# Rescheduling of the up-projection quads, their operand stores and the down-projection operand splits

A Trainium2 kernel in Tile, reviewed for correctness before it was run.

## The reference

~~~python
import math
import jax, jax.numpy as jnp
from jax import lax
import numpy as np
D_MODEL = 1024
BATCH = 1
SEQ = 1024
DEPTH = 1
N_META = 16
BLOCK = 128
META_PAD = BLOCK - N_META
RET_HEADS = 4
RET_DK = D_MODEL // 8
RET_DV = D_MODEL // 4
DIFF_HEADS = 8
DIFF_HD = D_MODEL // 16
DIFF_VD = 2 * DIFF_HD
CONV_WIDTH = D_MODEL
CONV_K = 3
N_BRANCH = 3
BRANCH_W = D_MODEL
D_FF = 4 * D_MODEL
EPS = 1e-6
NEG_INF = -1e30
IN_WIDTHS = (RET_HEADS * RET_DK, RET_HEADS * RET_DK, RET_HEADS * RET_DV, RET_HEADS * RET_DV,
             2 * DIFF_HEADS * DIFF_HD, 2 * DIFF_HEADS * DIFF_HD, DIFF_HEADS * DIFF_VD,
             CONV_WIDTH, CONV_WIDTH, CONV_WIDTH, N_BRANCH * D_MODEL)
D_IN = sum(IN_WIDTHS)
kernel_name = "hybrid_retention_diffattn_shortconv_block"
def rms_norm(x, w):
    xf = x.astype(jnp.float32)
    y = xf * lax.rsqrt(jnp.mean(xf * xf, axis=-1, keepdims=True) + EPS)
    return (y * w.astype(jnp.float32)).astype(x.dtype)
def head_layer_norm(y):
    yf = y.astype(jnp.float32)
    mu = jnp.mean(yf, axis=-1, keepdims=True)
    var = jnp.mean(jnp.square(yf - mu), axis=-1, keepdims=True)
    return ((yf - mu) * lax.rsqrt(var + EPS)).astype(y.dtype)
def pad_front(t, n):
    return jnp.pad(t, [(0, 0), (n, 0)] + [(0, 0)] * (t.ndim - 2))
def column_bounds():
    bounds, start = [], 0
    for w in IN_WIDTHS:
        bounds.append((start, start + w))
        start += w
    return bounds
def retention(q, k, v):
    b = q.shape[0]
    dt = q.dtype
    k = k * (RET_DK ** -0.5)
    q, k, v = (pad_front(t, META_PAD) for t in (q, k, v))
    nc = q.shape[1] // BLOCK
    def chunks(t):
        return t.reshape(b, nc, BLOCK, RET_HEADS, t.shape[-1]).transpose(1, 0, 3, 2, 4)
    log_g = jnp.log1p(-jnp.exp2(-5.0 - jnp.arange(RET_HEADS, dtype=jnp.float32)))
    i = jnp.arange(BLOCK, dtype=jnp.float32)
    dist = i[:, None] - i[None, :]
    intra = jnp.where(dist >= 0, jnp.exp(log_g[:, None, None] * jnp.maximum(dist, 0.0)), 0.0).astype(dt)
    q_decay = jnp.exp(log_g[:, None] * (i + 1.0)).astype(dt)
    k_decay = jnp.exp(log_g[:, None] * (BLOCK - 1.0 - i)).astype(dt)
    s_decay = jnp.exp(log_g * BLOCK).astype(dt)
    def step(state, qkv):
        qc, kc, vc = qkv
        scores = jnp.einsum('bhid,bhjd->bhij', qc, kc) * intra
        out = (jnp.einsum('bhij,bhjv->bhiv', scores, vc)
               + jnp.einsum('bhid,bhdv->bhiv', qc * q_decay[:, :, None], state))
        state = state * s_decay[:, None, None] + jnp.einsum('bhjd,bhjv->bhdv', kc * k_decay[:, :, None], vc)
        return state, out
    s0 = jnp.zeros((b, RET_HEADS, RET_DK, RET_DV), dt)
    _, out = lax.scan(step, s0, (chunks(q), chunks(k), chunks(v)))
    out = out.transpose(1, 0, 3, 2, 4).reshape(b, nc * BLOCK, RET_HEADS, RET_DV)
    return out[:, META_PAD:]
def diff_attention(q, k, v, lam, subln_w, lam_init):
    b = q.shape[0]
    q, k, v = (pad_front(t, META_PAD) for t in (q, k, v))
    p = q.shape[1]
    nb = p // BLOCK
    kt = k.transpose(0, 2, 3, 1, 4)
    vt = v.transpose(0, 2, 1, 3)
    qb = q.reshape(b, nb, BLOCK, DIFF_HEADS, 2, DIFF_HD).transpose(1, 0, 3, 4, 2, 5)
    slopes = jnp.exp2(-8.0 / DIFF_HEADS * (jnp.arange(DIFF_HEADS, dtype=jnp.float32) + 1.0))
    kpos = jnp.arange(p)
    scale = DIFF_HD ** -0.5
    def block(args):
        qblk, bi = args
        qpos = bi * BLOCK + jnp.arange(BLOCK)
        dist = (qpos[:, None] - kpos[None, :]).astype(jnp.float32)
        valid = (dist >= 0) & (kpos[None, :] >= META_PAD)
        logits = (jnp.einsum('bhmqd,bhmkd->bhmqk', qblk, kt, preferred_element_type=jnp.float32) * scale
                  - slopes[:, None, None, None] * dist)
        probs = jax.nn.softmax(jnp.where(valid, logits, NEG_INF), axis=-1)
        attn = probs[:, :, 0] - lam * probs[:, :, 1]
        return jnp.einsum('bhqk,bhkv->bhqv', attn.astype(vt.dtype), vt)
    out = lax.map(block, (qb, jnp.arange(nb)))
    out = out.transpose(1, 0, 3, 2, 4).reshape(b, p, DIFF_HEADS, DIFF_VD)[:, META_PAD:]
    return rms_norm(out, subln_w) * (1.0 - lam_init)
def short_conv(u, w):
    return lax.conv_general_dilated(
        u, w[:, None, :].astype(u.dtype), window_strides=(1,), padding=[(CONV_K - 1, 0)],
        dimension_numbers=('NWC', 'WIO', 'NWC'), feature_group_count=u.shape[-1])
def hybrid_layer(x, layer, norm1_w, w_in, conv_w, lam_vecs, subln_w, w_branch, w_out, norm2_w, w_up, w_down):
    b, l, _ = x.shape
    h = rms_norm(x, norm1_w)
    (rq, rk, rv, rg, dq, dk, dv, cb, cc, cx, gates) = [h @ w_in[:, s:e] for s, e in column_bounds()]
    ret = retention(rq.reshape(b, l, RET_HEADS, RET_DK), rk.reshape(b, l, RET_HEADS, RET_DK),
                    rv.reshape(b, l, RET_HEADS, RET_DV))
    ret = head_layer_norm(ret).reshape(b, l, BRANCH_W) * jax.nn.silu(rg)
    lam_init = 0.8 - 0.6 * math.exp(-0.3 * layer)
    lv = lam_vecs.astype(jnp.float32)
    lam = jnp.exp(jnp.sum(lv[0] * lv[1])) - jnp.exp(jnp.sum(lv[2] * lv[3])) + lam_init
    diff = diff_attention(dq.reshape(b, l, DIFF_HEADS, 2, DIFF_HD), dk.reshape(b, l, DIFF_HEADS, 2, DIFF_HD),
                          dv.reshape(b, l, DIFF_HEADS, DIFF_VD), lam, subln_w, lam_init).reshape(b, l, BRANCH_W)
    conv = cb * short_conv(cc * cx, conv_w)
    g = jax.nn.sigmoid(gates.astype(jnp.float32)).astype(x.dtype).reshape(b, l, N_BRANCH, D_MODEL)
    merged = (g[:, :, 0] * (ret @ w_branch[0]) + g[:, :, 1] * (diff @ w_branch[1])
              + g[:, :, 2] * (conv @ w_branch[2]))
    x = x + merged @ w_out
    u = jnp.square(jax.nn.relu(rms_norm(x, norm2_w) @ w_up))
    return x + u @ w_down
def setup_inputs(seed: int = 0) -> dict:
    key = jax.random.key(seed)
    ks = jax.random.split(key, 13)
    nrm = jax.random.normal
    f32 = jnp.float32
    return {
        "x": nrm(ks[0], (BATCH, SEQ, D_MODEL), f32),
        "meta_tokens": nrm(ks[1], (N_META, D_MODEL), f32),
        "norm1_w": 1.0 + 0.02 * nrm(ks[2], (DEPTH, D_MODEL), f32),
        "w_in": nrm(ks[3], (DEPTH, D_MODEL, D_IN), f32) * D_MODEL ** -0.5,
        "conv_w": nrm(ks[4], (DEPTH, CONV_K, CONV_WIDTH), f32) * CONV_K ** -0.5,
        "diff_lambda": 0.1 * nrm(ks[5], (DEPTH, 4, DIFF_HD), f32),
        "diff_subln_w": 1.0 + 0.02 * nrm(ks[6], (DEPTH, DIFF_VD), f32),
        "w_branch": nrm(ks[7], (DEPTH, N_BRANCH, BRANCH_W, D_MODEL), f32) * BRANCH_W ** -0.5,
        "w_out": nrm(ks[8], (DEPTH, D_MODEL, D_MODEL), f32) * D_MODEL ** -0.5,
        "norm2_w": 1.0 + 0.02 * nrm(ks[9], (DEPTH, D_MODEL), f32),
        "w_up": nrm(ks[10], (DEPTH, D_MODEL, D_FF), f32) * D_MODEL ** -0.5,
        "w_down": nrm(ks[11], (DEPTH, D_FF, D_MODEL), f32) * D_FF ** -0.5,
        "final_norm_w": 1.0 + 0.02 * nrm(ks[12], (D_MODEL,), f32),
    }
def reference(x, meta_tokens, norm1_w, w_in, conv_w, diff_lambda, diff_subln_w, w_branch, w_out,
              norm2_w, w_up, w_down, final_norm_w):
    b = x.shape[0]
    meta = jnp.broadcast_to(meta_tokens.astype(x.dtype)[None], (b, N_META, D_MODEL))
    h = jnp.concatenate([meta, x], axis=1)
    for layer in range(DEPTH):
        h = hybrid_layer(h, layer, norm1_w[layer], w_in[layer], conv_w[layer], diff_lambda[layer],
                         diff_subln_w[layer], w_branch[layer], w_out[layer], norm2_w[layer],
                         w_up[layer], w_down[layer])
    return rms_norm(h[:, N_META:], final_norm_w)
_drawn_inputs = setup_inputs
def setup_inputs(seed=0):
    import zlib
    import numpy as np
    out = dict(_drawn_inputs(seed))
    spreads = {}
    factors = {'diff_subln_w': 7.148, 'norm2_w': 3.545, 'final_norm_w': 2.875}
    for name, (base, spread) in spreads.items():
        noise = np.random.default_rng([zlib.crc32(name.encode()), seed]).standard_normal(out[name].shape)
        drawn = base * np.exp(spread * noise) if base else spread * noise
        out[name] = __import__('jax').numpy.asarray(drawn.astype(out[name].dtype))
    for name, factor in factors.items():
        out[name] = (out[name] * factor).astype(out[name].dtype)
    return out
~~~

## The kernel before

This version passed the check below.

Parts that the change does not touch are left out, as marked.

~~~python
import math
from contextlib import ExitStack, nullcontext
import numpy as np
import concourse.bacc as bacc
import concourse.bass as bass
import concourse.tile as tile
from concourse import mybir
from concourse._compat import with_exitstack
from concourse.bass_utils import run_bass_kernel_spmd
F32 = mybir.dt.float32
F32R = mybir.dt.float32r
I32 = mybir.dt.int32
AF = mybir.ActivationFunctionType
ALU = mybir.AluOpType
P = 128
D = 1024
SEQ = 1024
META = 16
T = SEQ + META
KT = D // P
FF = 4 * D
EPS = 1e-6
NEG = -1e30
LAM_INIT = 0.8 - 0.6 * math.exp(-0.3 * 0)
RH = 4
DH = 8
G_RQ, G_RK, G_RV, G_RG = 0, 4, 8, 16
G_DQ, G_DK, G_DV = 24, 32, 40
G_CB, G_CC, G_CX, G_GATE = 48, 56, 64, 72
CH_ALL = ((0, 348), (348, 346), (694, 346))
CH_TOK = ((META, 512), (META + 512, 512))
CH_CONV = ((META - 2, 342), (META + 340, 342), (META + 682, 342))
V_N1, V_N2, V_FN, V_CONV, V_SUB = 0, 8, 16, 24, 48
R_GK, R_KD, R_KM, R_S, R_S2 = 0, 4, 8, 12, 16
C_Z, C_ID, C_MASK, C_RT = 0, T, T + P, T + 2 * P
C_W = T + 2 * P + 20
SLOTS = {"H": 16, "A": 6, "Q": 4, "B": 4, "S": 2, "C": 8, "t2": 7, "R": 1}
PSB = {"mm": 3, "s": 2, "t": 2, "o": 1}
TCK = dict(schedule_with_timeline_sim=True)
TURNS = ("mm", "s", "t", "mm", "s", "t", "mm")
LOE = (0, 1)
SQP = (2,)
SQL = 0
VL = 2
HP = 0
LAG = 1
POOLF = ((1, 2, 3, 5, 6, 7), (1, 3, 5, 7), (1, 5))
TAIL = ((0, 512), (512, 256), (768, 256))
ATT_WAITS = (0, 0, 1, 1, 1, 2, 2, 2, 1, 1, 2, 2)
RET_WAITS = (2, 1, 2, 1, 2, 1, 2, 1, 2)
def split_cols(n):
    k = max(1, -(-n // 512))
    out, c = [], 0
    for i in range(k):
# ... lines 55 to 58 left out
        c += w
    return out
@with_exitstack
def trunk_kernel(ctx: ExitStack, tc, x, w_in, w_branch, w_out, w_up, w_down, w_down2, w_down3, vecs, lam_in, consts, y):
    nc = tc.nc
    PSUM = bass.MemoryType.PSUM
    mixers, gates = ExitStack(), ExitStack()
    cp = ctx.enter_context(tc.tile_pool(name="cp", bufs=1, side="left"))
    sm = mixers.enter_context(tc.tile_pool(name="sm", bufs=6, side="left"))
    ap = mixers.enter_context(tc.tile_pool(name="ap", bufs=1, side="left"))
    sp = mixers.enter_context(tc.tile_pool(name="sp", bufs=1, side="left"))
    xp = gates.enter_context(tc.tile_pool(name="xp", bufs=1, side="right"))
    wp = gates.enter_context(tc.tile_pool(name="wp", bufs=3, side="right"))
    ps = gates.enter_context(tc.tile_pool(name="ps", bufs=1, space=PSUM))
    dp = ctx.enter_context(tc.tile_pool(name="dp", bufs=1, space=bass.MemoryType.DRAM))
    uid = [0]
    def slot(tag, shape, dt=F32):
        uid[0] += 1
        return (xp if tag in ("H", "R", "t2") else sp).tile(shape, dt, tag=tag, bufs=SLOTS[tag], name=f"{tag}{uid[0]}")
    def bank(tag):
        uid[0] += 1
        return ps.tile([P, 512], F32, tag=tag, bufs=PSB[tag], name=f"p{tag}{uid[0]}")
    def small(shape, tag, dt=F32, bufs=4):
        uid[0] += 1
        return sm.tile(shape, dt, tag=tag, bufs=bufs, name=f"{tag}{uid[0]}")
    def dram(shape):
        uid[0] += 1
        return dp.tile(shape, F32, tag=f"d{uid[0]}", name=f"d{uid[0]}")
    v = nc.vector
    a = nc.scalar
    def f32(ap):
        return ap.bitcast(F32)
    cst = ap.tile([P, C_W], F32, name="cst")
    vec = cp.tile([P, 49], F32, name="vec")
    onesr = cp.tile([P, P], F32R, name="onesr")
    epst = cp.tile([P, 1], F32, name="epst")
    wsub = cp.tile([P, 1], F32, name="wsub")
    nlam = cp.tile([P, 1], F32, name="nlam")
    ma = [ap.tile([96, 256], F32R, name=f"ma{i}") for i in range(1)]
    vm = [ap.tile([96, P], F32R, name=f"vm{i}") for i in range(2)]
# ... lines 99 to 101 left out
    def rt(col, h, n=P):
        return cst[0:n, C_RT + col + h:C_RT + col + h + 1]
    with tc.high_priority():
        a.preload_act_table_set("natural_log_exp_and_others")
# ... lines 106 to 113 left out
    HW = D // 2
    last_load = [None]
    def weights(src, tag=None, lo_eng=nc.gpsimd):
        out = []
        with tc.high_priority():
            for z in range(2):
                uid[0] += 1
                raw = wp.tile([P, HW], F32, tag="raw", name=f"raw{uid[0]}")
                last_load[0] = nc.sync.dma_start(out=raw, in_=src[:, z * HW:(z + 1) * HW])
                if tag is None:
                    hi = wp.tile([P, HW], F32R, tag="whi", name=f"whi{uid[0]}")
                    lo = wp.tile([P, HW], F32R, tag="wlo", name=f"wlo{uid[0]}")
# ... lines 126 to 129 left out
                out.append((hi, lo))
        return out
    def kstep(pt, wt, xs, i, c0, w, start, stop):
        hi, lo = wt[i // 4]
# ... lines 134 to 137 left out
        nc.tensor.matmul(pt, lhsT=lo[:, s], rhs=xh[:, c0:c0 + w], start=False, stop=stop)
    turns = ["mm"]
    spin = [0]
    def next_bank():
        spin[0] += 1
        return bank(turns[spin[0] % len(turns)])
    def gemm(wt, xs, c0, w):
        pt = next_bank()[:, 0:w]
        n = len(xs)
        for i in range(n):
            kstep(pt, wt, xs, i, c0, w, i == 0, i == n - 1)
        return pt
    def gemm2(wt, xs):
        pts = [next_bank() for _ in range(2)]
        n = len(xs)
        for i in range(n):
            for j in range(2):
                kstep(pts[j], wt, xs, i, j * 512, 512, i == 0, i == n - 1)
        return pts
    def rstd_from(ssq, n, r, u):
        a.activation(out=r, in_=ssq, func=AF.Ln, scale=1.0 / n, bias=epst)
# ... lines 159 to 161 left out
        v.scalar_tensor_tensor(out=r, in0=u, scalar=1.5, in1=r, op0=ALU.add, op1=ALU.mult)
        return r
    def split_scaled(src, scale, hi, lo):
        a.activation(out=hi, in_=src, func=AF.Copy, scale=scale)
# ... lines 166 to 171 left out
    H = [(slot("H", [P, T], F32R), slot("H", [P, T], F32R)) for _ in range(KT)]
    R = slot("R", [P, T])
    def first_groups(g0, g1):
# ... lines 175 to 182 left out
        def step(j, i):
            for (c0, w), pt in zip(CH_ALL, pts[j]):
                kstep(pt[:, 0:w], wts[j], H, i, c0, w, i == 0, i == KT - 1)
        def squares(k):
# ... lines 187 to 196 left out
        for k in range(KT - SQL, KT):
            squares(k)
        for (c0, w), tag in zip(CH_ALL, ("o", "t", "o")):
            c = slice(c0, c0 + w)
            ssq = bank(tag)[:, 0:w]
            v.tensor_tensor(out=xr[0][:, c], in0=xr[0][:, c], in1=xr[KT - 1][:, c], op=ALU.add)
            nc.tensor.matmul(ssq, lhsT=ones, rhs=xr[0][:, c], start=True, stop=True)
            with tc.high_priority() if HP > 1 else nullcontext():
                rstd_from(ssq, D, R[:, c], slot("t2", [P, w]))
        for k in range(KT - VL, KT):
            step(1, k)
        return [[pt[:, 0:w] for (c0, w), pt in zip(CH_ALL, pp)] for pp in pts]
    def scaled(out, pt, c0, w):
        v.tensor_tensor(out=out, in0=pt, in1=R[:, c0:c0 + w], op=ALU.mult)
    def lambdas():
        lamt = slot("t2", [P, 320])
        nc.sync.dma_start(out=lamt[:, 0:256], in_=lam_in)
        lp = lamt[:, 256:320]
# ... lines 215 to 244 left out
    def diff_dense(h, out):
# ... lines 246 to 254 left out
        kk1 = slot("A", [P, T], F32R)
        for (c0, w), pt in zip(CH_ALL, kp):
            c = slice(c0, c0 + w)
            kt = slot("t2", [P, w])
            with tc.high_priority() if h == 0 and HP else nullcontext():
                scaled(kt, pt, c0, w)
# ... lines 261 to 268 left out
        vf = slot("B", [P, T])
        for (c0, w), pt in zip(CH_ALL, vp):
            scaled(vf[:, c0:c0 + w], pt, c0, w)
            yield
# ... lines 273 to 277 left out
        for c0, w in CH_TOK:
            pt = gemm(wt, H, c0, w)
            c = slice(c0 - META, c0 - META + w)
            qt = slot("t2", [P, w])
            v.scalar_tensor_tensor(out=qt, in0=pt, scalar=qs, in1=R[:, c0:c0 + w], op0=ALU.mult, op1=ALU.mult)
            a.copy(out=q0[0:64, c], in_=qt[0:64])
# ... lines 284 to 293 left out
    def diff_attn(h, ops):
# ... lines 295 to 298 left out
        def logits(b, m, st):
# ... lines 300 to 323 left out
            a.activation(out=pt, in_=pt, func=AF.Exp, scale=slope, bias=nb, accum_out=st[:, m:m + 1])
            return pt
        def combine(p0, p1, st):
            rs = small([P, 2], "rs")
# ... lines 328 to 330 left out
        def values(g, att):
# ... lines 332 to 337 left out
            for p in range(g + 1):
                tp = bank("t")
                ah = slot("t2", [P, 512], F32R)
                al = slot("t2", [P, 512], F32R)
                z = P if p == g else 0
                if z:
# ... lines 344 to 361 left out
        def subnorm(g):
            oc = o32[:, g * 256:(g + 1) * 256]
            wk = slot("t2", [P, 2, 256])
            sq = slot("t2", [P, 2, 256], F32R)
            a.activation(out=wk[:, 0], in_=oc, func=AF.Square)
            split(wk[:, 0], sq[:, 0], sq[:, 1])
# ... lines 368 to 420 left out
    def ret_dense(h, out):
# ... lines 422 to 434 left out
        def turn(z, vf):
# ... lines 436 to 438 left out
            if h == 0 and z == 0:
                mv = slot("t2", [META, P])
                a.copy(out=mv, in_=tp[0:META, 0:P])
                late.append(lambda: meta_stack(ma[0][:, 0:P], mv, True))
# ... lines 443 to 460 left out
    def ret_gate(h, yt):
        for z in range(2):
            wt = weights(w_in[G_RG + 2 * h + z])
            for c0, w in CH_TOK:
                pt = gemm(wt, H, c0, w)
                yc = yt[z][:, c0 - META:c0 - META + w]
                gt = slot("t2", [P, w])
                sg = slot("t2", [P, w])
                scaled(gt, pt, c0, w)
                a.activation(out=sg, in_=gt, func=AF.Sigmoid)
# ... lines 471 to 479 left out
    def ret_core(h, ops, yt):
# ... lines 481 to 497 left out
        for half in range(2):
            sps = bank("s")
            for i in range(4):
                c = half * 4 + i
                nc.tensor.matmul(sps[:, i * P:(i + 1) * P], lhsT=k32[:, META + c * P:META + (c + 1) * P],
                                 rhs=q32[:, c * P:(c + 1) * P], start=True, stop=True)
            ptf = slot("t2", [P, 4, P])
            v.scalar_tensor_tensor(out=ptf, in0=sps.rearrange("p (c i) -> p c i", i=P), scalar=rt(R_GK, h),
                                   in1=mask.unsqueeze(1).broadcast_to([P, 4, P]), op0=ALU.mult, op1=ALU.mult)
# ... lines 507 to 511 left out
        nc.tensor.matmul(up, lhsT=vm[h % 2], rhs=ma[0], start=True, stop=True)
        st = slot("t2", [P, 256])
        a.copy(out=st, in_=up)
        sh = slot("S", [P, 2, 256], F32R)
# ... lines 516 to 525 left out
        for c in range(8):
# ... lines 527 to 532 left out
            if c < 7:
                up = bank("s")[:, 0:256]
                mm3(up, (kth[:, cs], ktl[:, cs]), vc, True, True)
                nst = slot("t2", [P, 256])
                v.scalar_tensor_tensor(out=nst, in0=st, scalar=sdec, in1=up, op0=ALU.mult, op1=ALU.add)
                nsh = slot("S", [P, 2, 256], F32R)
# ... lines 539 to 543 left out
            if c % 2 == 1:
                bs = small([P, 2, 6], "bs")
                mv = small([P, 2, 2], "mv")
                ysb = slot("t2", [P, 2, 256])
                a.copy(out=ysb, in_=yp.rearrange("p (c v) -> p c v", v=256))
                for j in range(2):
# ... lines 550 to 606 left out
    pa = ctx.enter_context(tc.tile_pool(name="pa", side="left", **reuse))
    mp = ctx.enter_context(tc.tile_pool(name="mp", side="left", **reuse))
    RING = {"raw": 10, "w": 5, "t": 6, "g": 3, "k": 2, "X": 16}
    def half(i):
        return slice(i * 512, (i + 1) * 512)
    def temp(tag, shape, dt=F32):
        uid[0] += 1
        return (mp if tag in ("raw", "w") else mq).tile(shape, dt, tag=tag, bufs=RING[tag], name=f"{tag}{uid[0]}")
    def opnd(first, shape):
        uid[0] += 1
        pool, n = (pa, 8) if first else (pb, 6)
        return pool.tile(shape, F32R, tag="op", bufs=n, name=f"op{uid[0]}")
    ORDER = ("B11", "B21", "T1", "B22", "T2", "T3", "T4")
    PLAIN = {"B11": (0, 0), "B21": (1, 0), "B22": (1, 1)}
    BR = ((2, cT), (1, dT), (0, rT))
    GD = {br: dram([P, KT, SEQ]) for br, _ in BR}
    READY = ORDER[:5]
    TD = {br: {n: dram([P, 2, 4, 512] if n in READY else [P, 4, 512]) for n in ORDER} for br, _ in BR}
    def ready(br, k, n, src):
        w = temp("w", [P, 2, 512], F32R)
        split(src, w[:, 0], w[:, 1])
        nc.gpsimd.dma_start(out=TD[br][n][:, :, k], in_=f32(w))
    def branch_sums(br, k):
        src = dict(BR)[br]
        b = {}
        for z in range(2):
            for j in range(2):
                b[z, j] = temp("raw", [P, 512])
                nc.sync.dma_start(out=b[z, j], in_=src[:, 4 * z + k, half(j)])
        for n, zj in PLAIN.items():
            ready(br, k, n, b[zj])
        t1 = temp("raw", [P, 512])
        v.tensor_tensor(out=t1, in0=b[0, 1], in1=b[0, 0], op=ALU.subtract)
        t3, t2, t4 = b[1, 1], b[0, 0], b[1, 0]
        v.tensor_tensor(out=t3, in0=t3, in1=b[0, 1], op=ALU.subtract)
        v.tensor_tensor(out=t2, in0=t2, in1=t3, op=ALU.add)
        v.tensor_tensor(out=t4, in0=t4, in1=t2, op=ALU.subtract)
        for n, t in (("T3", t3), ("T4", t4)):
            nc.gpsimd.dma_start(out=TD[br][n][:, k], in_=t)
        ready(br, k, "T1", t1)
        ready(br, k, "T2", t2)
    turns[:] = TURNS
    last_sig = None
    SET = {}
    sums_todo = [(br, k) for br, _ in BR for k in range(4)]
    for n, (br, f) in enumerate((br, f) for br, _ in BR for f in range(KT)):
        wt = weights(w_in[G_GATE + br * KT + f], lo_eng=v)
        for c0, w in CH_TOK:
            pt = gemm(wt, H, c0, w)
            gt = slot("t2", [P, 512])
            scaled(gt, pt, c0, w)
            last_sig = a.activation(out=gt, in_=gt, func=AF.Sigmoid)
# ... lines 659 to 668 left out
    pb = ctx.enter_context(tc.tile_pool(name="pb", side="right", **reuse))
    mq = ctx.enter_context(tc.tile_pool(name="mq", side="right", **reuse))
    p8 = ctx.enter_context(tc.tile_pool(name="p8", space=PSUM, **reuse))
    def acc_bank():
        uid[0] += 1
        return p8.tile([P, 512], F32, tag="b", bufs=8, name=f"pb{uid[0]}")
    LP, LL = 2, 3
    steps = []
    work = {}
    fetch = {}
    soon = {}
    def at(table, s, fn):
        table.setdefault(s, []).append(fn)
    class Quad:
        def __init__(self, srcs, nk, B, use, pre=False):
            self.srcs, self.nk, self.B, self.use, self.pre = srcs, nk, B, use, pre
            self.A = [[None, None] for _ in range(7)]
            self.raw = {}
            self.kept = {}
        def fill(self, i):
            for p in range(2):
                t = temp("raw", [P, 512])[:, 0:self.nk * P]
                nc.sync.dma_start(out=t, in_=self.srcs[p][i])
                self.raw[p, i] = t
# ... lines 693 to 698 left out
        def op(self, i, p, src):
            w = temp("w", [P, 2, 512], F32R)[:, :, 0:self.nk * P]
            split(src, w[:, 0], w[:, 1])
            self.A[i][p] = (w[:, 0], w[:, 1])
        def prep(self, i, half):
            r = self.raw
            comb = lambda d, x0, x1, o: v.tensor_tensor(out=d, in0=x0, in1=x1, op=o)
            for p in range(2) if half == 0 else ():
                if i == 2:
                    s1 = r[p, 4] = temp("raw", [P, 512])[:, 0:self.nk * P]
                    comb(s1, r[p, 2], r[p, 3], ALU.add)
                elif i == 3:
# ... lines 711 to 715 left out
        def pe(self, i, p):
            if i == 0:
                self.kept["ch", p] = acc_bank()
            if i == 1 or i == 2:
                self.kept["pt", p] = acc_bank()
            pt = self.kept["pt" if i in (1, 2, 3) else "ch", p]
            more = i >= 3
            w, b, nk = self.A[i][p], self.B[ORDER[i]], self.nk
            for k in range(nk):
                s = slice(k * P, (k + 1) * P)
                first = k == 0 and not more
                nc.tensor.matmul(pt, lhsT=w[0][:, s], rhs=b[0][:, k], start=first, stop=False, skip_group_check=True)
                nc.tensor.matmul(pt, lhsT=w[0][:, s], rhs=b[1][:, k], start=False, stop=False, skip_group_check=True)
                nc.tensor.matmul(pt, lhsT=w[1][:, s], rhs=b[0][:, k], start=False, stop=k == nk - 1, skip_group_check=True)
        def keep(self, pt):
            t = temp("t", [P, 512])
            a.copy(out=t, in_=pt)
            return t
        def copy(self, i, p):
            K = self.kept
            if i == 2:
                K["p5", p] = self.keep(K["pt", p])
            elif i == 4:
                K["u2", p] = self.keep(K["ch", p])
            elif i == 5:
                self.add(K["ch", p], K["p5", p])
        def add(self, pt, sb):
            v.tensor_tensor(out=sb, in0=pt, in1=sb, op=ALU.add)
        def evac(self, i, p):
            K = self.kept
            if i == 0:
                K["p1", p] = self.keep(K["ch", p])
            elif i == 1:
                self.add(K["pt", p], K["p1", p])
                self.use(p, 0, 0, K["p1", p])
            elif i == 4:
                self.add(K["pt", p], K["u2", p])
                self.use(p, 0, 1, K["u2", p])
            elif i == 5:
                self.use(p, 1, 1, K["p5", p])
            elif i == 6:
                self.use(p, 1, 0, K["ch", p])
    def open_op(B, name, nk, left):
        if nk == 4:
            B[name] = (opnd(left, [P, 4, 512]), opnd(left, [P, 4, 512]))
        else:
            both = opnd(left, [P, 2, 2, 512])
            B[name] = (both[:, 0], both[:, 1])
    G = nc.gpsimd
    def turn_over(L, B, nk, source, in_parts, left_names):
        def load(name, z):
            if z == 0:
                open_op(B, name, nk, name in left_names)
            G.dma_start(out=f32(B[name][z]), in_=source(name)[:, z])
        whole = []
        for i, name in enumerate(ORDER):
            if name in in_parts:
                for z in range(2):
                    at(fetch, L + i + 1 + z, lambda name=name, z=z: load(name, z))
            else:
                at(fetch, L + i + 1, lambda name=name: whole_load(name))
                whole += [(name, k) for k in range(nk)]
        def whole_load(name):
            open_op(B, name, nk, name in left_names)
            G.dma_start(out=f32(B[name][1]), in_=source(name))
        def split_op(name, k):
            oh, ol = B[name]
            split(f32(ol[:, k]), oh[:, k], ol[:, k])
        turns = [5] + [6] * 3 + [7] * 2 + [8] * 2 + [9] * 2 + [10] * 4 + [11] * 6
        for n, (name, k) in zip(turns[len(turns) - len(whole):], whole):
            at(work, L + n, lambda name=name, k=k: split_op(name, k))
    def product_step(q, i):
        steps.append((lambda: q.load(i), lambda p: q.prep(i, p), lambda p: q.pe(i, p), lambda p: q.evac(i, p), lambda p: q.copy(i, p)))
    def pairs_of(w, quad):
        return [[w[2 * p + r][:, half(z)] for r in range(2) for z in range(2)] for p in (2 * quad, 2 * quad + 1)]
    M = {}
    FIRST = ORDER[:4]
    SETS = {2: SET, 1: {}, 0: {}}
    for n, (br, _) in enumerate(BR):
        for quad in range(2):
            L = len(steps)
            gt = {}
            def gate_load(r, j, br=br, quad=quad, gt=gt):
                for p in range(2):
                    gt[p, r, j] = temp("g", [P, 512])
                    nc.sync.dma_start(out=gt[p, r, j], in_=GD[br][:, 4 * quad + 2 * p + r, half(j)])
            def use(p, r, j, src, br=br, quad=quad, gt=gt):
                f = 4 * quad + 2 * p + r
                g = gt[p, r, j]
                if br == 2:
                    M[f, j] = temp("X", [P, 512])
                    v.tensor_tensor(out=M[f, j], in0=src, in1=g, op=ALU.mult)
                else:
                    v.tensor_tensor(out=g, in0=src, in1=g, op=ALU.mult)
                    v.tensor_tensor(out=M[f, j], in0=M[f, j], in1=g, op=ALU.add)
            for s, (r, j) in ((-1, (0, 0)), (2, (0, 1)), (4, (1, 1)), (5, (1, 0))):
                at(fetch, L + s, lambda r=r, j=j, fn=gate_load: fn(r, j))
            q = Quad(pairs_of(w_branch[br * KT:(br + 1) * KT], quad), 4, SETS[br], use)
            for i in range(7):
                product_step(q, i)
        if n < 2:
            nxt = BR[n + 1][0]
            turn_over(L, SETS[nxt], 4, lambda name, nxt=nxt: TD[nxt][name], READY, FIRST)
    def last_load(name):
        open_op(SET, name, 4, False)
        if name in READY:
            for z in range(2):
                G.dma_start(out=f32(SET[name][z]), in_=TD[2][name][:, z])
        else:
            G.dma_start(out=f32(SET[name][1]), in_=TD[2][name])
    def last_split(name):
        oh, ol = SET[name]
        for k in range(4):
            split(f32(ol[:, k]), oh[:, k], ol[:, k])
    for i, name in enumerate(ORDER[4:]):
        at(fetch, i, lambda name=name: last_load(name))
        if name not in READY:
            at(work, 2 + i, lambda name=name: last_split(name))
    MO = {}
    KO = (0, 1, 2, 3, 4, 6, 5, 7)
    def merged(f, js):
        if f not in MO:
            MO[f] = opnd(True, [P, 2, SEQ])
        for j in js:
            split(M[f, j], MO[f][:, 0, half(j)], MO[f][:, 1, half(j)])
    for s, todo in ((3, ((0, (0, 1)), (1, (0, 1)))), (4, ((2, (0, 1)), (3, (0, 1)))), (5, ((4, (0,)), (6, (0,)))),
                    (8, ((4, (1,)), (6, (1,)))), (9, ((5, (1,)), (7, (1,))))):
        for f, js in todo:
            at(work, L + s, lambda f=f, js=js: merged(f, js))
    at(soon, L + 7, lambda: [merged(f, (0,)) for f in (5, 7)])
    S0 = len(steps)
    X2 = {}
    xd = dram([P, KT, SEQ])
    xin, sq, acc, R2 = {}, {}, {}, {}
    class Out:
# ... lines 851 to 853 left out
        def load(self):
            self.raw = [temp("raw", [P, 512]) for _ in range(2)]
            for z in range(2):
                nc.sync.dma_start(out=self.raw[z], in_=w_out[self.f][:, half(z)])
        def load_x(self):
            self.x = temp("g", [P, 512])
            nc.sync.dma_start(out=self.x, in_=x[:, self.f, META + self.j * 512:META + self.j * 512 + 512])
        def prep(self, z):
            w = temp("w", [P, 2, 512], F32R)
            split(self.raw[z], w[:, 0], w[:, 1])
            self.w.append(w)
# ... lines 865 to 874 left out
        def evac(self, p):
            if p == 0:
                return
            f, j = self.f, self.j
            xc = X2[f, j] = temp("X", [P, 512])
            v.tensor_tensor(out=xc, in0=self.pt, in1=self.x, op=ALU.add)
            if f == 0:
                acc[j] = temp("k", [P, 512])
                a.activation(out=acc[j], in_=xc, func=AF.Square)
            else:
                sq[j] = temp("t", [P, 512])
                a.activation(out=sq[j], in_=xc, func=AF.Square)
                if f < KT - 1:
                    v.tensor_tensor(out=acc[j], in0=acc[j], in1=sq[j], op=ALU.add)
        def store(self):
            G.dma_start(out=xd[:, self.f, half(self.j)], in_=X2[self.f, self.j])
    for j in range(2):
        for f in range(KT):
            o = Out(j, f)
            s = len(steps)
            at(fetch, s - 2, o.load_x)
            at(fetch, s + 1, o.store)
            steps.append((o.load, o.prep, o.pe, o.evac, lambda p: None))
    def token_scale(j):
        ssq = acc_bank()
        nc.tensor.matmul(ssq, lhsT=ones, rhs=acc[j], start=True, stop=False)
        nc.tensor.matmul(ssq, lhsT=ones, rhs=sq[j], start=False, stop=True)
        R2[j] = rstd_from(ssq, D, temp("k", [P, 512]), temp("t", [P, 512]))
    US = {}
    U_LEFT = ORDER[3:]
    def blk(z, j, k):
        return X2[4 * z + k, j]
    def normalise(z, j, k):
        xc = blk(z, j, k)
        f = 4 * z + k
        v.scalar_tensor_tensor(out=xc, in0=xc, scalar=vec[:, V_N2 + f:V_N2 + f + 1], in1=R2[j], op0=ALU.mult, op1=ALU.mult)
    def up_ops(name, src, ks):
        if name not in US:
            open_op(US, name, 4, name in U_LEFT)
        for k in ks:
            split(blk(*src, k), US[name][0][:, k], US[name][1][:, k])
    def up_plain(name, ks):
        for k in ks:
            normalise(*PLAIN[name], k)
        up_ops(name, PLAIN[name], ks)
    def differ(dst, x0, x1, ks=range(4)):
        for k in ks:
            v.tensor_tensor(out=blk(*dst, k), in0=blk(*x0, k), in1=blk(*x1, k), op=ALU.subtract)
    def up_t1(ks):
        for k in ks:
            normalise(0, 1, k)
        differ((0, 1), (0, 1), (0, 0), ks)
        up_ops("T1", (0, 1), ks)
    E0 = len(steps)
    mid = {S0 + 9: lambda: token_scale(0), E0: lambda: token_scale(1)}
    for n, name in enumerate(ORDER[:2]):
        for z in range(2):
            at(work, S0 + 10 + 2 * n + z, lambda name=name, z=z: up_plain(name, (2 * z, 2 * z + 1)))
    def up_norm(name):
        for k in range(4):
            normalise(*PLAIN[name], k)
    for n, fn in ((1, lambda: up_t1((0, 1))), (2, lambda: up_t1((2, 3))), (3, lambda: up_norm("B22")),
                  (4, lambda: up_ops("B22", (1, 1), range(4))), (5, lambda: differ((1, 1), (1, 1), (0, 1))),
                  (6, lambda: up_ops("T2", (1, 1), range(4))), (6, lambda: differ((0, 0), (1, 1), (0, 0))),
                  (7, lambda: up_ops("T3", (0, 0), range(4))), (7, lambda: differ((1, 0), (1, 0), (1, 1))),
                  (8, lambda: up_ops("T4", (1, 0), range(4)))):
        at(work, E0 + n, fn)
    BLOCKS = ((0, 4), (4, 4), (8, 4), (12, 2))
    U_READY = ("B11", "B21")
    U_PARTS = [U_READY if n == 4 else ORDER for _, n in BLOCKS]
    UD = [{name: dram([P, 2, n, 512] if name in U_PARTS[b] else [P, n, 512]) for name in ORDER} for b, (_, n) in enumerate(BLOCKS)]
    UL = [dram([P, 2, SEQ]) for _ in range(4)]
    FIRST_U = ["g", "g", "g", "k"]
    now = [0]
    def up_use(pair):
        U = {}
        def put(dst, src):
            at(fetch, now[0] + 1, lambda: G.dma_start(out=dst, in_=src))
        b = min(pair // 4, 3)
        def in_parts(u, dst):
            h = temp("X", [P, 512])
            split(u, h.bitcast(F32R), u.bitcast(F32R))
            put(dst(0), h)
            put(dst(1), u)
        def store(name, u):
            if name in U_PARTS[b]:
                in_parts(u, lambda z: UD[b][name][:, z, pair - 4 * b])
            else:
                put(UD[b][name][:, pair - 4 * b], u)
        def use(p, r, j, src):
            if pair in (4, 5) and (r, j) == (0, 0):
                u = src
            else:
                u = temp(FIRST_U[pair] if pair < 4 and (r, j) == (0, 0) else "X", [P, 512])
            U[r, j] = u
            a.activation(out=u, in_=src, func=AF.Relu)
            a.activation(out=u, in_=u, func=AF.Square)
            if pair >= 14:
                at(work, now[0] + 1, lambda: in_parts(u, lambda z: UL[2 * (pair - 14) + r][:, z, half(j)]))
                return
            if (r, j) == (1, 1) and "B22" not in U_PARTS[b]:
                store("B22", u)
            if (r, j) == (1, 0):
                at(work, now[0] + 3 + (2 if pair >= 12 else 3) * p, sums)
        def sums():
            t3, t2, t4 = (temp("X", [P, 512]) for _ in range(3))
            v.tensor_tensor(out=t3, in0=U[1, 1], in1=U[0, 1], op=ALU.subtract)
            v.tensor_tensor(out=t2, in0=t3, in1=U[0, 0], op=ALU.add)
            v.tensor_tensor(out=U[0, 1], in0=U[0, 1], in1=U[0, 0], op=ALU.subtract)
            v.tensor_tensor(out=t4, in0=U[1, 0], in1=t2, op=ALU.subtract)
            for name, t in (("T1", U[0, 1]), ("T3", t3), ("T2", t2), ("T4", t4), ("B11", U[0, 0]), ("B21", U[1, 0])):
                store(name, t)
            if "B22" in U_PARTS[b]:
                store("B22", U[1, 1])
        return use
    ups = []
    for q in range(8):
        uses = [up_use(p) for p in (2 * q, 2 * q + 1)]
        ups.append(Quad(pairs_of(w_up, q), 4, US, lambda p, r, j, src, uses=uses: uses[p](p, r, j, src), pre=q < 3))
    for q, i in [(q, i) for q in range(3) for i in range(2)] + [(q, i) for q in range(3) for i in range(2, 7)] + \
            [(q, i) for q in range(3, 8) for i in range(7)]:
        product_step(ups[q], i)
    DS = [{} for _ in BLOCKS]
    D0 = len(steps)
    XR = {}
    def load_res(p, r, j):
        XR[2 * p + r, j] = temp("X", [P, 512])
        nc.sync.dma_start(out=XR[2 * p + r, j], in_=xd[:, 2 * p + r, half(j)])
    for quad in range(2):
        for s, (r, j) in ((0, (0, 0)), (2, (0, 1)), (3, (1, 1)), (4, (1, 0))):
            for p in range(2):
                at(fetch, D0 + 7 * quad + s, lambda p=2 * quad + p, r=r, j=j: load_res(p, r, j))
    def down_use(p, r, j, src):
        xc = XR[2 * p + r, j]
        v.tensor_tensor(out=xc, in0=src, in1=xc, op=ALU.add)
    for b, (p0, nk) in enumerate(BLOCKS):
        turn_over(len(steps) - 7, DS[b], nk, lambda name, b=b: UD[b][name], U_PARTS[b], U_LEFT)
        for quad in range(2):
            srcs = []
            for fp in (2 * quad, 2 * quad + 1):
                w = w_down[4 * b + fp] if nk == 4 else w_down2[fp]
                srcs.append([w[:, (2 * r + z) * nk * P:(2 * r + z + 1) * nk * P] for r in range(2) for z in range(2)])
            q = Quad(srcs, nk, DS[b], lambda p, r, j, src, quad=quad: down_use(2 * quad + p, r, j, src))
            for i in range(7):
                product_step(q, i)
    us, wts = [], []
    def last_u(j):
        both = opnd(True, [P, 2, SEQ])
        G.dma_start(out=f32(both), in_=UL[j])
        us.append((both[:, 0], both[:, 1]))
    def last_w(fp):
        w = opnd(False, [P, 2, 2, HW])
        pair = []
        for z in range(2):
            raw = temp("raw", [P, HW])
            nc.sync.dma_start(out=raw, in_=w_down3[fp][:, z * HW:(z + 1) * HW])
            split(raw, w[:, z, 0], w[:, z, 1])
            pair.append((w[:, z, 0], w[:, z, 1]))
        wts.append(pair)
    N = len(steps)
    for j in range(4):
        at(fetch, N - 12 + j, lambda j=j: last_u(j))
        at(work, (N - 8 + 2 * j) if j < 3 else N, lambda j=j: last_w(j))
    with tc.issue_after(getattr(last_sig, "ins", last_sig)):
        a.preload_act_table_set("natural_log_exp_and_others")
    with tc.manual_schedule():
        for s in range(-LL, N + 2):
            now[0] = s
            if 0 < s <= N:
                steps[s - 1][4](1)
                steps[s - 1][3](0)
                steps[s - 1][3](1)
            for fn in soon.get(s, ()):
                fn()
            if 0 <= s < N:
                steps[s][2](0)
                if s in mid:
                    mid[s]()
                steps[s][2](1)
            if 0 <= s + LP < N:
                steps[s + LP][1](0)
            if 0 <= s < N:
                steps[s][4](0)
            if 0 <= s + LP < N:
                steps[s + LP][1](1)
            for fn in work.get(s, ()):
                fn()
            if 0 <= s + LL < N:
# ... lines 1063 to 1065 left out
    def last_down(c0, w):
        acc = None
        j, c = c0 // 512, slice(c0 % 512, c0 % 512 + w)
        for f in range(KT):
# ... lines 1070 to 1073 left out
            v.tensor_tensor(out=xc, in0=pt, in1=xc, op=ALU.add)
            sq = temp("t", [P, w])
            a.activation(out=sq, in_=xc, func=AF.Square)
            if f == 0:
# ... lines 1078 to 1084 left out
        nc.tensor.matmul(ssq, lhsT=ones, rhs=sq, start=False, stop=True)
        r = rstd_from(ssq, D, temp("t", [P, w]), temp("t", [P, w]))
        n = 2
        for k2 in range(KT // n):
# ... lines 1089 to 1095 left out
    for _ in range(KT):
        next(pieces[0])
    for done, cur in zip(pieces, pieces[1:]):
        for f in range(KT):
            next(cur)
            if f >= LAG:
                next(done, None)
        for _ in done:
            pass
    for _ in pieces[-1]:
        pass
def shape_consts():
# ... lines 1108 to 1116 left out
    for h in range(RH):
# ... lines 1118 to 1122 left out
        cols[:, R_S2 + h] = np.exp(2 * lg * (r + 1))
    return np.concatenate([z, ident, mask, cols], axis=1).astype(np.float32)
def tile_cols(w):
    k, n = w.shape
    return np.ascontiguousarray(w.reshape(k // P, P, n // P, P).transpose(2, 1, 0, 3)).reshape(n // P, P, k)
def kernel(x, meta_tokens, norm1_w, w_in, conv_w, diff_lambda, diff_subln_w, w_branch, w_out,
           norm2_w, w_up, w_down, final_norm_w):
# ... lines 1130 to 1154 left out
    aps = [nc.dram_tensor(k, t.shape, F32, kind="ExternalInput").ap() for k, t in arrays.items()]
    out = nc.dram_tensor("y", (P, KT, SEQ), F32, kind="ExternalOutput").ap()
# ... lines 1157 to 1159 left out
    yt = r.results[0]["y"]
    return np.ascontiguousarray(yt.transpose(1, 0, 2).reshape(D, SEQ).T).reshape(1, SEQ, D)
~~~

## The change

The change evens out the work around the hand-over from the up projection to the down projection. Quad 6, whose pairs 12 and 13 feed the short last Strassen block, now runs before quads 3, 4 and 5, and its seven stored operands are spread over two steps. The hi halves for pairs 12 and above come from the idle "g" and "k" rings, which leaves the "X" ring for the sums. The splits of whole-loaded operands in `turn_over` are spread at about three per step.

~~~diff
--- before.py
+++ after.py
@@ -780,10 +780,11 @@
             G.dma_start(out=f32(B[name][1]), in_=source(name))
         def split_op(name, k):
             oh, ol = B[name]
             split(f32(ol[:, k]), oh[:, k], ol[:, k])
-        turns = [5] + [6] * 3 + [7] * 2 + [8] * 2 + [9] * 2 + [10] * 4 + [11] * 6
-        for n, (name, k) in zip(turns[len(turns) - len(whole):], whole):
+        n0 = 8 - len(whole) // nk
+        turns = [8, 8, 10, 10, 10, 10, 11, 11] if len(whole) == 8 else [n0 + 2 + n // 3 for n in range(len(whole))]
+        for n, (name, k) in zip(turns, whole):
             at(work, L + n, lambda name=name, k=k: split_op(name, k))
     def product_step(q, i):
         steps.append((lambda: q.load(i), lambda p: q.prep(i, p), lambda p: q.pe(i, p), lambda p: q.evac(i, p), lambda p: q.copy(i, p)))
     def pairs_of(w, quad):
@@ -945,15 +946,19 @@
     UD = [{name: dram([P, 2, n, 512] if name in U_PARTS[b] else [P, n, 512]) for name in ORDER} for b, (_, n) in enumerate(BLOCKS)]
     UL = [dram([P, 2, SEQ]) for _ in range(4)]
     FIRST_U = ["g", "g", "g", "k"]
     now = [0]
+    spare = [0]
+    def pick_h():
+        spare[0] += 1
+        return "gggkk"[spare[0] % 5]
     def up_use(pair):
         U = {}
         def put(dst, src):
             at(fetch, now[0] + 1, lambda: G.dma_start(out=dst, in_=src))
         b = min(pair // 4, 3)
         def in_parts(u, dst):
-            h = temp("X", [P, 512])
+            h = temp(pick_h() if pair >= 12 else "X", [P, 512])
             split(u, h.bitcast(F32R), u.bitcast(F32R))
             put(dst(0), h)
             put(dst(1), u)
         def store(name, u):
@@ -974,26 +979,28 @@
                 return
             if (r, j) == (1, 1) and "B22" not in U_PARTS[b]:
                 store("B22", u)
             if (r, j) == (1, 0):
-                at(work, now[0] + 3 + (2 if pair >= 12 else 3) * p, sums)
+                at(work, now[0] + 3 + (2 if pair in (10, 11) else 3) * p, sums)
         def sums():
             t3, t2, t4 = (temp("X", [P, 512]) for _ in range(3))
             v.tensor_tensor(out=t3, in0=U[1, 1], in1=U[0, 1], op=ALU.subtract)
             v.tensor_tensor(out=t2, in0=t3, in1=U[0, 0], op=ALU.add)
             v.tensor_tensor(out=U[0, 1], in0=U[0, 1], in1=U[0, 0], op=ALU.subtract)
             v.tensor_tensor(out=t4, in0=U[1, 0], in1=t2, op=ALU.subtract)
-            for name, t in (("T1", U[0, 1]), ("T3", t3), ("T2", t2), ("T4", t4), ("B11", U[0, 0]), ("B21", U[1, 0])):
+            done = (("T1", U[0, 1]), ("T3", t3), ("T2", t2), ("T4", t4), ("B11", U[0, 0]), ("B21", U[1, 0]))
+            if "B22" in U_PARTS[b]:
+                at(work, now[0] + 1, lambda: [store(name, t) for name, t in done[4:] + (("B22", U[1, 1]),)])
+                done = done[:4]
+            for name, t in done:
                 store(name, t)
-            if "B22" in U_PARTS[b]:
-                store("B22", U[1, 1])
         return use
     ups = []
     for q in range(8):
         uses = [up_use(p) for p in (2 * q, 2 * q + 1)]
         ups.append(Quad(pairs_of(w_up, q), 4, US, lambda p, r, j, src, uses=uses: uses[p](p, r, j, src), pre=q < 3))
     for q, i in [(q, i) for q in range(3) for i in range(2)] + [(q, i) for q in range(3) for i in range(2, 7)] + \
-            [(q, i) for q in range(3, 8) for i in range(7)]:
+            [(q, i) for q in (6, 3, 4, 5, 7) for i in range(7)]:
         product_step(ups[q], i)
     DS = [{} for _ in BLOCKS]
     D0 = len(steps)
     XR = {}
~~~

## The check

The check is the build for the chip, then a run in the instruction-level simulator with its race detector on. The run must end, and the outputs must be finite and agree with the reference within bounds. The ways it can end:

A. it passes
B. a data race: two accesses to the same memory (SBUF, PSUM or DRAM) that nothing orders, a PSUM bank conflict among them
C. a semaphore race: a wait that different increments can meet, or an increment or clear that is not ordered with a wait and can change what the wait sees
D. deadlock or hang: instructions wait on each other for ever, whether the build finds the cycle, the simulator stops, or the run times out
E. NaN or inf turns up in an output or on the way
F. wrong values: finite, but they differ from the reference by more than the check allows
G. a read of memory that was never written or still holds another tile's data, or an access out of bounds
H. the build refuses the kernel: no space, an operand or instruction that the hardware rules do not allow, or a check of the builder such as low-precision accumulation
I. the chip stops the program with an error

## The review, before the run

Numbering: `S0` = 42, `E0` = 58, `D0` = `E0`+56, `N` = `D0`+56. Within a step the visible order is evac, soon, pe, prep, work. The omitted tail lines must hold the load and the `fetch` list.

**Split turns.** With 20 whole splits, `n0` = 3 and the turns run 5 + n//3.
- T1 is split at L+5 and L+6, B22 by L+7, T2 by L+8, T3 by L+10, T4 by L+11.
- The loads are at L+3 to L+7 and the matmuls at L+9 to L+13, so every split sits between its load and its use.
- The branch list `[8, 8, 10, 10, 10, 10, 11, 11]` splits T3 by L+10 and T4 by L+11, against uses at L+12 and L+13.
- Block 3 has no whole operands, so its list is empty. Safe.

**Quad order.** Quad 6 takes steps `E0`+21 to 27 and quads 3, 4, 5, 7 follow.
- Pair 12 sums fall at `E0`+31 and pair 13 at +34. Pairs 10 and 11 fall at +52 and +54.
- Block 2 is first loaded at `D0`+22 and block 3 at `D0`+36, both after these steps. DRAM tiles carry tracked dependencies.

**X ring, 16 slots.** At `E0`+31 there are 8 U tiles, 2 from quad 3 and 3 sums, so 13. At `E0`+38 and `E0`+52 the two hi halves bring it to 15. It fits.

**g and k rings, 3 and 2 slots.**
- `FIRST_U` tiles of pairs 0 to 3 are stored by `E0`+23. `R2` is last read at `E0`+3. The rings are free at `E0`+31.
- `pick_h` gives g, g, k, k for T1, T3, T2, T4, then g.
- Pairs 14 and 15 take two hi halves per step at +52, +55, +56 and +57. The puts free each slot in time.

**Delayed stores, the least trusted place.** `done` starts with six entries. For block 3, `U_PARTS[3]` is all of `ORDER`, so this branch runs for pairs 12 and 13:

`at(work, now[0] + 1, lambda: [store(name, t) for name, t in done[4:] + (("B22", U[1, 1]),)])`
`done = done[:4]`

The lambda does not copy `done[4:]`. It holds the variable `done` of that `sums()` call, and the next line rebinds that variable to four entries. When the lambda runs one step later, `done[4:]` is `()`. It stores B22 only.

The immediate loop stores T1, T3, T2 and T4. B11 (`U[0, 0]`) and B21 (`U[1, 0]`) are stored by nobody, for either pair. The old code stored all six directly and then B22.

`UD[3]["B11"]` and `UD[3]["B21"]` are `[P, 2, 2, 512]` DRAM tiles with unique tags, and `store` is their only writer. For block 3 `turn_over` still queues `G.dma_start(out=f32(B[name][z]), in_=source(name)[:, z])` for every name in `ORDER`, at L = `D0`+35. The B11 loads at L+1 and L+2 and the B21 loads at L+2 and L+3 therefore read DRAM that was never written.

Other blocks are unaffected: `"B22" in U_PARTS[b]` is false there, and B11 and B21 go through the immediate loop.

The other captures hold up. `put` binds `dst` and `src` as call arguments, `in_parts` binds `u`, and `U` and `b` are never rebound.

**Numerics and hardware rules.** Dtypes, shapes, PSUM banks and the matmul start/stop pattern are unchanged. The missing operands would carry NaN into the block 3 products if the read itself were let through, so E is the nearest alternative. A builder objection to a tile with readers but no writer is also possible.

Chances: A 3%, B 1%, C 1%, D 6%, E 13%, F 3%, G 70%, H 3%, I 0%.
Forecast: G

## The result

The version produced NaN or inf.

~~~text
NonfiniteError: d2452_14196 has 131072 nan elements, 100%
~~~

## The repair

A later version passed the same check. Against the failing version:

~~~diff
--- before.py
+++ after.py
@@ -983,19 +983,20 @@
                 at(work, now[0] + 3 + (2 if pair in (10, 11) else 3) * p, sums)
         def sums():
             t3, t2, t4 = (temp("X", [P, 512]) for _ in range(3))
             v.tensor_tensor(out=t3, in0=U[1, 1], in1=U[0, 1], op=ALU.subtract)
             v.tensor_tensor(out=t2, in0=t3, in1=U[0, 0], op=ALU.add)
             v.tensor_tensor(out=U[0, 1], in0=U[0, 1], in1=U[0, 0], op=ALU.subtract)
             v.tensor_tensor(out=t4, in0=U[1, 0], in1=t2, op=ALU.subtract)
             done = (("T1", U[0, 1]), ("T3", t3), ("T2", t2), ("T4", t4), ("B11", U[0, 0]), ("B21", U[1, 0]))
             if "B22" in U_PARTS[b]:
-                at(work, now[0] + 1, lambda: [store(name, t) for name, t in done[4:] + (("B22", U[1, 1]),)])
+                rest = done[4:] + (("B22", U[1, 1]),)
+                at(work, now[0] + 1, lambda: [store(name, t) for name, t in rest])
                 done = done[:4]
             for name, t in done:
                 store(name, t)
         return use
     ups = []
     for q in range(8):
         uses = [up_use(p) for p in (2 * q, 2 * q + 1)]
         ups.append(Quad(pairs_of(w_up, q), 4, US, lambda p, r, j, src, uses=uses: uses[p](p, r, j, src), pre=q < 3))
     for q, i in [(q, i) for q in range(3) for i in range(2)] + [(q, i) for q in range(3) for i in range(2, 7)] + \
~~~

## Why

**The fault.** `sums()` in `up_use` splits the final stores over two steps when B22 belongs to `U_PARTS[b]`:

`at(work, now[0] + 1, lambda: [store(name, t) for name, t in done[4:] + (("B22", U[1, 1]),)])`
`done = done[:4]`

The lambda captures the variable `done`, not the slice. Nothing evaluates `done[4:]` until the lambda runs from `work` one step later. By then that call's `done` is the four-entry tuple T1, T3, T2, T4, so `done[4:]` is `()`. The lambda stores B22 alone. The loop below it stores the first four. B11 and B21 are stored by neither.

**Which tiles.** Only block 3 has B22 in its `U_PARTS`, because `U_PARTS` gives `ORDER` to the block with `n` of 2. Pairs 12 and 13 are the only pairs with `b` = 3 that reach `sums()`, since pairs 14 and 15 return earlier. Both lose B11 and B21. `UD[3]["B11"]` and `UD[3]["B21"]` have no other writer in the code shown.

**From there to the message.** `turn_over` for block 3 is called with L = `D0`+35. It queues `G.dma_start(out=f32(B[name][z]), in_=source(name)[:, z])` for each name:
- B11 with `z` = 0 at L+1;
- B11 with `z` = 1 and B21 with `z` = 0 at L+2;
- B21 with `z` = 1 at L+3.

The source tile is `[P, 2, 2, 512]`, so one `[:, z]` half is 128 × 2 × 512 = 131072 elements. That is the count in `d2452_14196 has 131072 nan elements, 100%`. Among the DRAM reads shown, only a block 3 half has this size: the halves and whole loads of the four-pair blocks have 128 × 4 × 512 = 262144 elements, and a `store` put has 65536.

The name starts with "d", as `dram()` names its tiles. The simulator fills memory that was never written with NaN, so all of the half is NaN. No earlier tile owned those bytes.

**The repair.** Two lines cure it. `rest = done[4:] + (("B22", U[1, 1]),)` evaluates the slice before `done` is rebound. The new lambda iterates over `rest`, which is never rebound, so B11, B21 and B22 are stored one step later. This restores the missing writes and does not merely silence the check: the operands now hold data and the later version passed.

`done = done[:4]` stays unchanged and is harmless once nothing delayed reads `done`. The quad order `(6, 3, 4, 5, 7)`, `pick_h`, the new `turns` and the changed spacing of `sums` are all kept by the version that passed, so they are not the cause.

**Not settled.** The message does not say whether d2452 is B11 or B21, because the full `uid` count runs through lines left out. The queue order makes B11 with `z` = 0 the likely one.

## On a chip

Yes, by the code: the block 3 products would take B11 and B21 from DRAM that this run never wrote, and their results are added to the residual through `down_use`, so nothing would make the output right. What those DRAM bytes would hold on a chip is stated by nothing shown, so the error might well be finite and raise no alarm.

## The review in hindsight

The review named the cause exactly but chose another letter. The deciding step was reading the lambda as a closure over a variable that the next line rebinds: "When the lambda runs one step later, `done[4:]` is `()`." It then showed that `store` is the only writer of the two tiles and gave the loads that read them.

The flaw is in how the failure would be reported. It wrote "The missing operands would carry NaN into the block 3 products if the read itself were let through". That left a refused read as the main case without checking it. These bytes had no earlier owner. Never-written memory is filled with NaN, so the first load of a `[:, z]` half finds nothing but NaN. For this DRAM tile, read as `F32`, that leads to E.

## What to carry to other kernels

When a change turns an immediate action into a queued lambda, list every name the lambda reads and check that none is rebound before it runs; bind a slice to its own name that nothing rebinds, and a loop value as a default argument, as `lambda name=name, z=z: load(name, z)` does. Then count the writers of each destination tile against its readers, name by name. To forecast the symptom of a missing write, ask which memory is read and in what dtype: a never-written DRAM tile read as `F32` shows up in this simulator as NaN, and the element count can identify the access that read it.
